# A change to a kernel

A Trainium2 kernel in raw Bass. Each change is traced through the code before it is run; then its result is given, and at the end why.

## The inputs

From the reference program:

~~~python
D_MODEL = 1024
BATCH = 1
SEQ = 256
DEPTH = 1
HEAD_DIM = 64
N_BRANCHES = 4
BRANCH_WIDTH = D_MODEL // 4
A_HEADS = BRANCH_WIDTH // HEAD_DIM
A_PATTERNS = ((128, 1), (512, 4), (2048, 16))
A_BLOCK = 128
B_HEADS = BRANCH_WIDTH // HEAD_DIM
B_LATENT = D_MODEL // 16
IDX_HEADS = 8
IDX_DIM = 32
TOPK_MAX = 256
TOPK_DIV = 4
Q_BLOCK = 128
C_HEADS = 4
C_KEY_DIM = 32
C_VAL_DIM = BRANCH_WIDTH // C_HEADS
C_GATE_RANK = 16
C_GATE_TAU = 16.0
C_CHUNK = 64
D_HEADS = 4
D_HEAD_SIZE = BRANCH_WIDTH // D_HEADS
D_DECAY_RANK = 16
D_ICLR_RANK = 16
D_GATE_RANK = 32
D_GN_EPS = 64e-5
D_IN_WIDTH = 3 * BRANCH_WIDTH + D_DECAY_RANK + D_ICLR_RANK + D_GATE_RANK
RPB_BUCKETS = 32
RPB_MAX_DIST = 2048
RPB_HEADS = A_HEADS + B_HEADS
MOE_GROUPS = 4
MOE_PER_GROUP = 8
MOE_EXPERTS = MOE_GROUPS * MOE_PER_GROUP
MOE_TOPK = 2
MOE_HIDDEN = 256
DN_ALPHA = (2 * DEPTH) ** 0.25
DN_BETA = (8 * DEPTH) ** -0.25
LN_EPS = 1e-5
IN_WIDTH = sum(w for _, w in IN_SPLITS)
DEPTH_2 = 2
GRID_W = 64
def setup_inputs(seed=0):
    out = dict(first_inputs(seed))
    for name, value in second_inputs(seed + 1).items():
        if name != "x":
            out[name + "_2"] = value
    return out
def setup_inputs(seed=0):
    import zlib
    import numpy as np
    out = dict(_drawn_inputs(seed))
    spreads = {}
    factors = {'b_kv_gain': 5.534,
     'c_a_up': 2.863,
     'c_norm_gain': 4.887,
     'd_w2': 4.626,
     'd_a0': 6.289,
     'd_k_k': 8.0,
     'd_k_a': 4.491,
     'd_gn_w': 6.473,
     'd_gn_b': 8.0,
     'ln_b': 3.063,
     'router_g_bias': 8.0,
     'router_e_bias': 7.97,
     'ctx_2': 5.646,
     'l0_q_gain_2': 8.0,
     'l0_k_gain_2': 8.0,
     'l0_rpb_2': 8.0,
     'l0_ln1_b_2': 2.796,
     'l0_conv_b_2': 8.0,
     'l0_ln2_b_2': 2.796,
     'l1_cq_gain_2': 8.0,
     'l1_ckv_gain_2': 8.0,
     'l1_w_uq_2': 5.625,
     'l1_ln1_b_2': 2.926,
     'l1_conv_b_2': 36.273,
     'l1_ln2_b_2': 2.868}
    for name, (base, spread) in spreads.items():
        noise = np.random.default_rng([zlib.crc32(name.encode()), seed]).standard_normal(out[name].shape)
        drawn = base * np.exp(spread * noise) if base else spread * noise
        out[name] = __import__('jax').numpy.asarray(drawn.astype(out[name].dtype))
    for name, factor in factors.items():
        out[name] = (out[name] * factor).astype(out[name].dtype)
    return out
~~~

## The kernel

This version passes the check below. Parts that the changes do not touch are left out, as marked.

~~~python
import math
from contextlib import ExitStack
import numpy as np
import concourse.bass as bass
# ... lines 5 to 10 stand in the diff
P = 128
D = 1024
KC = D // P
S = 256
NBANK = 8
RING = 6
SPLIT_RING = 3
BLOCKS = 8
TILE = BLOCKS * P
# ... lines 20 to 22 left out
MLA_SCALE = 96 ** -0.5
TAKEN = -3e38
# ... lines 25 to 30 stand in the diff
CH = 64
NCH = S // CH
# ... lines 33 to 44 left out
IN_BLOCKS = ["iq0", "iq1", "ik", "iw", "ckv", "bq0", "bq1", "small", "dr0", "dr1", "dk0", "dk1", "dv0", "dv1",
             "cq", "ck", "cv0", "cv1", "cg0", "cg1", "aq0", "aq1", "ak0", "ak1", "av0", "av1"]
# ... lines 47 to 53 stand in the diff
    first, at = {}, 0
    for name, n in order:
# ... lines 56 to 70 stand in the diff
        out[name] = (at, n)
        at += n
# ... lines 73 to 88 left out
def build(nc, wall, consts, params, xin, ctxin, rpb_pad, out):
    first, n_tiles, stage_tiles = stream_plan()
    split_order = [first[st] + n for st in SPLIT for n in range(stage_tiles[st])]
# ... lines 92 to 98 stand in the diff
        return t
    with ExitStack() as ctx:
        def sb(name, shape, dtype=F32):
            return ctx.enter_context(nc.sbuf_tensor(name, shape, dtype))
# ... lines 103 to 105 left out
        def sem(name):
            if name not in sems:
                sems[name] = ctx.enter_context(nc.semaphore(name))
            return sems[name]
        ring = sb("ring", [P, RING, TILE])
        w_hi = sb("w_hi", [P, SPLIT_RING, TILE], F32R)
        w_lo = sb("w_lo", [P, SPLIT_RING, TILE], F32R)
# ... lines 113 to 115 left out
        XC = sb("XC", [P, KC, 2 * S])
# ... lines 117 to 119 left out
        BIGR = as_f32r("BIG_f32r", 3 * 4096)
# ... lines 121 to 124 left out
        SV = sb("SV", [P, 96])
        arena_n = 17472
        AR = sb("AR", [P, arena_n])
        ARR = as_f32r("AR_f32r", arena_n)
        ps = [ctx.enter_context(nc.psum_tensor(f"bank{b}", [P, 512], F32))[:, :] for b in range(NBANK)]
        def c_(name):
            o, n = CONST[name]
            return con[:, o:o + n]
# ... lines 133 to 138 left out
            def take_f32r(self, *shape):
                return self.take(*shape, region=self.region_f32r)
# ... lines 141 to 153 left out
        X1 = XC[:, :, 0:S]
# ... lines 155 to 213 left out
        def ln_bufs(n):
            z = Z[:, 0:KC * n].rearrange("p (k t) -> p k t", k=KC)
# ... lines 216 to 233 stand in the diff
        kb = a2.take(4, 512)
        V0 = a2.take(4, 640)
# ... lines 236 to 263 left out
        y1_hi, y1_lo = [BIGR[:, o:o + 2048].rearrange("p (k t) -> p k t", k=KC) for o in (8192, 10240)]
# ... lines 265 to 271 stand in the diff
        w_free = sem("ring_slots_freed")
        w_high = sem("weight_high_parts")
        w_split = sem("weight_tiles_split")
        w_used = sem("split_tiles_used")
# ... lines 276 to 326 left out
        plan = []
        def add(*names):
            plan.extend(names)
# ... lines 330 to 346 left out
        plan.append("ALL_BANKS")
# ... lines 348 to 354 stand in the diff
            + [("l0in", m) for m in range(7, 13)] + [("rope0", m) for m in range(5)] \
# ... lines 356 to 359 left out
        for half, chunks in enumerate((range(UP_A), range(UP_A, FF))):
# ... lines 361 to 369 left out
        for half, chunks in enumerate((range(UP_A), range(UP_A, FF))):
# ... lines 371 to 374 left out
        job, at, uses = {}, 0, [0] * NBANK
        moe_uses = None
        turn = NBANK
        for name in plan:
# ... lines 379 to 381 left out
            if name == "ALL_BANKS":
# ... lines 383 to 388 left out
                continue
# ... lines 390 to 398 stand in the diff
            at += 1
        def bank(eng, name):
            b, use = job[name]
            eng.wait_ge(bank_ready[b], use)
            return ps[b]
        def evacuated(eng, name):
            b, use = job[name]
            eng.wait_ge(bank_free[b], use)
        def frees(ins, name):
            ins.then_inc(bank_free[job[name][0]], 1)
        def bc(ap, n):
            return ap.unsqueeze(1).broadcast_to([ap.shape[0], n, ap.shape[1]])
        block = ctx.enter_context(nc.Block())
        @block.sync
        def _(sp):
            for t in range(RING):
                if t == 1:
# ... lines 416 to 437 stand in the diff
                sp.dma_start(out[k], X1[:, k, :]).then_inc(sem("stored"), 16)
            sp.wait_ge(sem("stored"), 16 * KC)
        @block.gpsimd
        def _(gp_):
            evacuated(gp_, "t5")
            gp_.dma_start(scr_t5, rows8[0:8, :].unsqueeze(1).broadcast_to([8, 16, 512])).then_inc(sem("t5_rows"), 16)
            gp_.wait_ge(sem("t5_rows"), 16)
            for i in range(2):
                for a in range(8):
                    src = bass.AP(scr_t5.tensor, 255 - P * i - 16 * a, [[511, 16], [16 * 512, 8], [1, S]])
                    gp_.dma_start(bias1[16 * a:16 * a + 16, :, i, :], src).then_inc(sem("bias1"), 16)
# ... lines 449 to 460 stand in the diff
                        src = bass.AP(scr_na.tensor, h * CH * 896 + (3 - 2 * i - r) * P + 63,
# ... lines 462 to 474 stand in the diff
                if use > 1:
                    pe.wait_ge(bank_free[b], use - 1)
                return ps[b]
            def mm(o, lhsT, rhs, start=True, stop=True, done=None, **kw):
                ins = nc.tensor.matmul(o, lhsT, rhs, start=start, stop=stop, **kw)
                note(ins, done)
            def note(ins, done):
                if done is not None:
                    ins.then_inc(bank_ready[job[done][0]], 1)
                elif state["pending"] is not None:
                    ins.then_inc(*state["pending"])
                    state["pending"] = None
            def release():
                if state["held"]:
                    free = w_used if state["tile"] in split_at else w_free
                    more = 0
                    if state["pending"] is not None:
                        assert state["pending"][0] is free
                        more = state["pending"][1]
                    state["pending"] = (free, state["held"] + more)
                    state["held"] = 0
            def tile(stage, n):
                t = first[stage] + n
                if t != state["tile"]:
# ... lines 499 to 501 left out
                    if t in split_at:
                        pe.wait_ge(w_split, split_at[t] + 1)
                    else:
                        pe.wait_ge(w_ready[t % RING], 16 * (t // RING + 1))
# ... lines 506 to 509 left out
            def hold(stage, n0, n):
                ws = [tile(stage, n0)]
                for q in range(1, n):
                    t = first[stage] + n0 + q
                    if q < n - 1:
                        pe.wait_ge(w_ready[t % RING], 16 * (t // RING + 1))
# ... lines 516 to 518 left out
            def held_last():
                pe.wait_ge(w_ready[state["tile"] % RING], 16 * (state["tile"] // RING + 1))
# ... lines 521 to 527 left out
            def split_product(o, w, blk, x_hi, x_lo, start, stop, done=None, **kw):
                cs = slice(blk * P, (blk + 1) * P)
                split_sum(o, (w[0][:, cs], w[1][:, cs]), (x_hi, x_lo), start, stop, done, **kw)
# ... lines 531 to 538 left out
            def transpose(o, i, ident, done=None):
                note(nc.tensor.transpose(o, i, ident), done)
# ... lines 541 to 791 left out
                        w = tile("merge", m * 5 + n)
# ... lines 793 to 798 left out
                    w = tile("merge", m * 5 + 4)
# ... lines 800 to 811 left out
            pe.wait_ge(sem("ln_out"), KC)
            router = p_("router").rearrange("p (k n) -> p k n", k=KC)
            for t in range(2):
                b = open_(("rt", t))
# ... lines 816 to 871 stand in the diff
            for kind, n in L0_ORDER:
# ... lines 873 to 882 left out
                elif n == 5:
                    b = open_(("l0in", n))
                    w = tile("l0in", n)
                    for t in range(4):
                        ts = slice(t * P, (t + 1) * P)
                        for k in range(KC):
                            cs = slice(k * P, (k + 1) * P)
                            last = t == 3 and k == KC - 1
# ... lines 891 to 897 left out
                w = tile("l0in", 14 + k // 2)
# ... lines 899 to 910 left out
            for m in range(KC):
                b = open_(("l0out", m))
                split_linear(("l0out", m), "l0out", m * KC, KC, (y0_hi, y0_lo), b, None if m else (sem("y_split"), 0))
# ... lines 914 to 953 left out
                        split_product(b[:, q * S:(q + 1) * S], tile("l1uq", n // BLOCKS), n % BLOCKS, cq_hi[:, k, :],
                                      cq_lo[:, k, :], k == 0, k == 5,
                                      bank_ready[job[("uq", m)][0]] if q and k == 5 else None)
# ... lines 957 to 987 left out
        def _(act):
            seq = [0]
            chain = sem("act_seq")
            def step(ins, name=None):
                if name is None:
                    seq[0] += 1
                    ins.then_inc(chain, 1)
                    act.wait_ge(chain, seq[0])
                else:
                    counts[name] = counts.get(name, 0) + 1
                    ins.then_inc(sem(name), 1)
                    act.wait_ge(sem(name), counts[name])
            counts = {}
            def tell(ins, name):
                counts[name] = counts.get(name, 0) + 1
                ins.then_inc(sem(name), 1)
# ... lines 1004 to 1086 left out
            act.wait_ge(w_ready[3], 16)
# ... lines 1088 to 1206 left out
            act.wait_ge(sem("merged"), KC)
            tell(f(mg_hi[:, KC - 1, :], mergedT[:, KC - 1, :], ACT.Copy), "merged_high")
# ... lines 1209 to 1264 stand in the diff
                h_high(512, 0)(k)
            for n in range(18):
# ... lines 1267 to 1284 left out
                src = b.rearrange("p (a b) -> p a b", a=4) if n == 5 else b[:, :]
# ... lines 1286 to 1318 left out
                def hidden_high(j):
                    act.wait_ge(sem("ff_raw"), l * FF + j + 1)
                    tell(f(u_hi[:, j % HF, 0:n], u_raw[:, j % 2, 0:n], ACT.Copy), "ff_high")
# ... lines 1322 to 1382 left out
        def _(dve):
# ... lines 1384 to 1388 left out
            def low(i, t, r_need):
                dve.wait_ge(w_high, r_need)
                V.tensor_tensor(w_lo[:, i % SPLIT_RING, :], ring[:, t % RING, :],
                                w_hi[:, i % SPLIT_RING, :].bitcast(F32), ALU.subtract).then_inc(w_split, 1)
            def feed(stage, n):
                t = first[stage] + n
                end = split_at[min(t + SPLIT_RING, run_end(t + 1 if t >= 0 else 1)) - 1] + 1
                for i in range(fed[0], end):
                    low(i, split_order[i], i + 1)
                fed[0] = max(fed[0], end)
            def rest(o, x, high):
                return V.tensor_tensor(o, x, high.bitcast(F32), ALU.subtract)
            def step(ins, name=None):
                if name is None:
                    seq[0] += 1
                    ins.then_inc(chain, 1)
                    dve.wait_ge(chain, seq[0])
                else:
                    counts[name] = counts.get(name, 0) + 1
                    ins.then_inc(sem(name), 1)
                    dve.wait_ge(sem(name), counts[name])
            def tell(ins, name):
                counts[name] = counts.get(name, 0) + 1
                ins.then_inc(sem(name), 1)
# ... lines 1413 to 1713 left out
            for m in range(KC):
# ... lines 1715 to 1731 left out
                     "gates_used")
# ... lines 1733 to 1738 stand in the diff
                frees(V.scalar_tensor_tensor(z[:, m, :], X1[:, m, :], ALPHA1, b[:, 0:S], ALU.mult, ALU.add),
# ... lines 1740 to 1743 left out
            def first_max(t, vals, m, eq, incl, oh, w):
                step(V.tensor_scalar(eq, vals, m, None, ALU.is_equal))
# ... lines 1746 to 1762 stand in the diff
                frees(V.tensor_tensor(lg[:, t, :], b[:, 0:36], p_("router_bias"), ALU.add), ("rt", t))
# ... lines 1764 to 1766 left out
                R = [rt[:, t, n, :] for n in range(12)]
# ... lines 1768 to 1776 left out
                step(V.scalar_tensor_tensor(R[5], R[8], 4 * NEG, R[5], ALU.mult, ALU.add))
# ... lines 1778 to 1829 stand in the diff
                step(V.tensor_copy(SV[0:1, 54:55], z[0:1, m, 0:1]), "mean_in")
            feed("l0in", 0)
            layer_norm("b", S, 1e-5)
            def modulate(l, q, n, which):
# ... lines 1834 to 1836 left out
                def chunk(k):
                    if k < KC:
                        dve.wait_ge(sem("ln_out"), nth(which) + (min(2 * k + 2, KC) if which == "b" else k + 1))
# ... lines 1840 to 1943 left out
            def hidden_low(l, j, n):
                dve.wait_ge(sem("ff_high"), l * FF + j + 1)
                tell(rest(u_lo[:, j % HF, 0:n], u_raw[:, j % 2, 0:n], u_hi[:, j % HF, 0:n]), "ff_split")
# ... lines 1947 to 1978 left out
            feed("l1uq", stage_tiles["l1uq"] - 1)
# ... lines 1980 to 1994 left out
            for k in range(KC):
                dve.wait_ge(sem("ln_out"), nth("f") + k + 1)
# ... lines 1997 to 1999 left out
    def put(name, a, rows=P):
# ... lines 2001 to 2004 left out
    half = np.arange(P) // 64
# ... lines 2006 to 2011 left out
    pos = np.arange(S)
# ... lines 2013 to 2056 left out
        for half in range(2):
# ... lines 2058 to 2061 left out
def lay_out(v):
    f32 = np.float32
    def blocks(w, order="mk"):
        kk, mm = w.shape
        b = w.reshape(kk // P, P, mm // P, P)
        b = b.transpose(2, 0, 1, 3) if order == "mk" else b.transpose(0, 2, 1, 3)
        return b.reshape(-1, P, P)
    def tiles(bl):
        n = -(-len(bl) // BLOCKS)
        if len(bl) < n * BLOCKS:
            bl = np.concatenate([bl, np.zeros((n * BLOCKS - len(bl), P, P), f32)])
        return bl.reshape(n, BLOCKS, P, P).transpose(0, 2, 1, 3).reshape(n, P, TILE)
# ... lines 2074 to 2091 left out
    parts = [w1]
# ... lines 2093 to 2096 left out
    mg = np.concatenate([gt.transpose(1, 0, 2, 3, 4).reshape(KC, 32, P, P),
                         br.transpose(1, 0, 2, 3, 4).reshape(KC, 8, P, P)], 1).reshape(-1, P, P)
# ... lines 2099 to 2106 stand in the diff
    parts.append(w[:, 1792:].reshape(4, 2, P, 512).transpose(0, 2, 1, 3).reshape(4, P, TILE))
# ... lines 2108 to 2110 left out
    def ff(l):
        up = tiles(blocks(v[f"l{l}_w_up_2"]).reshape(2, FF, KC, P, P).transpose(1, 0, 2, 3, 4).reshape(-1, P, P))
        down = v[f"l{l}_w_down_2"]
# ... lines 2114 to 2123 left out
    for which in (1, 0):
        parts.append(ukv[:, :, :, which, :].reshape(2, P, TILE))
# ... lines 2126 to 2132 stand in the diff
        a = np.asarray(a, f32)
        par[r0:r0 + a.shape[0], o:o + a.shape[1]] = a
# ... lines 2135 to 2170 left out
    rows = np.zeros((34, 8), f32)
# ... lines 2172 to 2177 left out
    xt = np.ascontiguousarray(v["x"][0].T).reshape(KC, P, S)
# ... lines 2179 to 2191 left out
~~~

## The check

Each version is built for the chip and then run in the instruction-level simulator with its race detector on. The run must end, and the outputs must be finite and agree with the reference within bounds. A version can fail by a data race, a semaphore race, a deadlock, NaN or inf, wrong values, a read of memory that it has not written, or a refusal by the build. The simulator fills memory that was never written with NaN and refuses most reads of bytes that still belong to an earlier tile. The race detector takes semaphore waits and drains, with what follows from them, as order. Queue order serves between TensorE's matmuls and transposes, except in the row-tile case below; on another engine it does not order a compute instruction's write after an earlier compute instruction's read, whatever the distance. It also counts as data races, when nothing orders them, two engines on one PSUM bank and 32-partition quadrant, reads included; two matmuls from different row tiles of one tiling mode into one bank and quadrant; and two Pool instructions in which different Q7 cores both read or both write the same 16 partitions, the cores being counted from each operand's start partition. A wait on an engine's compute instruction covers its earlier compute instructions. Most reads of SBUF or PSUM bytes last written under another tensor's name are refused, padding included.

## Change 1, to the kernel above

~~~diff
--- before.py
+++ after.py
@@ -5,6 +5,7 @@
 from concourse import mybir
 F32 = mybir.dt.float32
 F32R = mybir.dt.float32r
+I32 = mybir.dt.int32
 ALU = mybir.AluOpType
 ACT = mybir.ActivationFunctionType
 AX = mybir.AxisListType
@@ -25,6 +26,10 @@
 ALPHA1 = 2.0 ** 0.25
 ALPHA2 = 4.0 ** 0.25
 EXPERTS = 32
+SLOTS = 64
+EXTRA = 2 * S // (SLOTS + 1)
+MOE_BLOCKS = EXPERTS + EXTRA
+AWAY = 1e4
 FF = 22
 HF = FF // 2
 ADA = 6 * D
@@ -47,7 +52,7 @@
 R_W, R_A, R_G, R_C = 0, 32, 64, 96
 def stream_plan():
     order = [("in", 26), ("ada0", ADA // 128), ("ada1", ADA // 128), ("merge", 40), ("out", 8)]
-    order += [("moe", 6 * EXPERTS)]
+    order += [("moe", 6 * MOE_BLOCKS)]
     order += [("l0in", 18), ("l0out", 8), ("l0upA", 24), ("l0downA", HF), ("l0upB", 20), ("l0downB", HF)]
     order += [("l1in", 9), ("l1uq", 12), ("l1ukv", 4), ("l1out", 8), ("l1upA", 24), ("l1downA", HF), ("l1upB", 20),
               ("l1downB", HF)]
@@ -56,15 +61,15 @@
         first[name] = at
         at += n
     return first, at, dict(order)
-SPLIT = ("in", "merge", "out", "moe", "l0in", "l0out", "l0upA", "l0downA", "l0upB", "l0downB", "l1in", "l1uq", "l1out", "l1upA", "l1downA", "l1upB", "l1downB")
+SPLIT = ("in", "merge", "out", "l0in", "l0out", "l0upA", "l0downA", "l0upB", "l0downB", "l1in", "l1uq", "l1out", "l1upA", "l1downA", "l1upB", "l1downB")
 UP_A = HF + 1
-def moe_tiles():
-    tiles = []
-    for e in range(EXPERTS):
-        tiles += [("gate", e), ("up", e)]
-        if e:
-            tiles.append(("down", e - 1))
-    return tiles + [("down", EXPERTS - 1)]
+def moe_stream():
+    items = []
+    for b in range(MOE_BLOCKS):
+        items += [(b, q) for q in range(4)]
+        if b:
+            items += [(b - 1, 4), (b - 1, 5)]
+    return items + [(MOE_BLOCKS - 1, 4), (MOE_BLOCKS - 1, 5)]
 def columns(items):
     at, out = 0, {}
     for name, n in items:
@@ -92,7 +97,7 @@
     split_at = {t: i for i, t in enumerate(split_order)}
     whole_at = {t: i for i, t in enumerate(t for t in range(n_tiles) if t not in split_at)}
     moe0 = first["moe"]
-    split0 = split_at[moe0]
+    moe1 = moe0 + stage_tiles["moe"]
     def run_end(t):
         while t < n_tiles and (t in split_at) == ((t - 1) in split_at or t == 0):
             t += 1
@@ -216,18 +221,35 @@
             sq = SQ[:, 0:KC * n].rearrange("p (k t) -> p k t", k=KC)
             return z, sq
         aM = Arena(AR, arena_n, 0, ARR)
-        gate_bc = aM.take(EXPERTS, S)
-        m_sg = aM.take(2, 2, S)
-        m_t = aM.take(2, 2, S)
-        mh_hi = aM.take_f32r(2, 2, S)
-        mh_lo = aM.take_f32r(2, 2, S)
+        iota = aM.take(512)
+        ones_row = aM.take(512)
+        later = aM.take(P)
         lg = aM.take(2, 36)
         rt = aM.take(2, 12, 32)
-        gateT = aM.take(S)
+        r_pos = aM.take(2, 2, 32)
+        r_cnt = aM.take(6, 32)
+        r_two = aM.take(4, 2)
+        r_ov = aM.take(3, EXTRA, 32)
+        r_few = aM.take(8, EXTRA)
+        slot_of = aM.take(2, EXTRA)
+        slot_gate = aM.take(2, EXTRA)
+        f_starts = aM.take(MOE_BLOCKS)
+        i_starts = aM.take(MOE_BLOCKS).bitcast(I32)
+        i_experts = aM.take(EXTRA).bitcast(I32)
+        sel = aM.take_f32r(2, 512)
+        Xs = aM.take(KC, 2 * S + SLOTS)
+        Xb = aM.take(2, KC, SLOTS)
+        m_h = aM.take(S)
+        m_sg = aM.take(2, SLOTS)
+        m_hT = aM.take(2, 2, SLOTS)
+        m_y = aM.take(512)
+        m_sel = aM.take(2, 2, 2 * SLOTS)
+        m_selT = aM.take(3, S)
+        assert aM.at <= arena_n - 4160
+        xt_hi = BIGR[:, 8192:10240].rearrange("p (t d) -> p t d", t=2)
+        xt_lo = BIGR[:, 10240:12288].rearrange("p (t d) -> p t d", t=2)
         def in_split(n):
             return [BIGR[:, o:o + KC * n].rearrange("p (k t) -> p k t", k=KC) for o in (8192, 4096)]
-        mx_hi = BIGR[:, 8192:10240].rearrange("p (k t) -> p k t", k=KC)
-        mx_lo = BIGR[:, 10240:12288].rearrange("p (k t) -> p k t", k=KC)
         a2 = Arena(AR, arena_n, 0, ARR)
         Q0 = a2.take(5, 512)
         qb = a2.take(4, 512)
@@ -265,7 +287,6 @@
         tq1 = SQ[:, 3072:4096].rearrange("p (a b) -> p a b", a=2)
         scr_t5 = nc.dram_tensor("t5_rows", [8, 16, 512], F32, kind="Internal").ap()
         scr_na = nc.dram_tensor("na_rows", [8, CH, 896], F32, kind="Internal").ap()
-        scr_gate = nc.dram_tensor("gate_rows", [EXPERTS, S], F32, kind="Internal").ap()
         bank_ready = [sem(f"bank_ready{b}") for b in range(NBANK)]
         bank_free = [sem(f"bank_free{b}") for b in range(NBANK)]
         w_ready = [sem(f"weights_in_slot{s}") for s in range(RING)]
@@ -348,7 +369,8 @@
         for m in range(KC):
             add(("gt", m, 0), ("gt", m, 1), ("br", m, 0), ("br", m, 1))
         add(*[("out1", m) for m in range(KC)], ("mean", "a"), ("var", "a"))
-        add(("rt", 0), ("rt", 1), "BANK4", "gateT")
+        add(("rt", 0), ("rt", 1), *[("xt", t, half) for t in range(2) for half in range(2)], "pos",
+            *[("gx", k) for k in range(KC)])
         plan.append("MOE")
         add(("mean", "b"), ("var", "b"))
         L0_ORDER = [("l0in", m) for m in range(7)] + [("qms", m) for m in range(5)] \
@@ -390,9 +412,6 @@
             if name == "MOE":
                 moe_uses = list(uses)
                 continue
-            if name == "BANK4":
-                at += -(at - 4) % NBANK
-                continue
             b = at % turn
             uses[b] += 1
             job[name] = (b, uses[b])
@@ -416,22 +435,41 @@
                     sp.wait_ge(sem("x_in"), 16)
                 sp.dma_start(ring[:, t, :], wall[t]).then_inc(w_ready[t], 16)
             t = RING
+            pad = stage_tiles["moe"] - 6 * EXPERTS
+            stream = moe_stream()
+            expert = {}
             while t < n_tiles:
                 old = t - RING
                 place = split_at if old in split_at else whole_at
                 freed = w_split if old in split_at else w_free
                 end = min(run_end(old + 1) + RING, n_tiles)
-                rounds = (end - t) // RING
+                for edge in (moe0, moe1):
+                    if t < edge:
+                        end = min(end, edge)
+                in_moe = moe0 <= t < moe1
+                back = pad if t >= moe1 else 0
+                rounds = 0 if in_moe else (end - t) // RING
                 if rounds > 1:
                     with sp.Fori(0, rounds) as r:
                         for q in range(RING):
                             sp.wait_ge(freed, r * RING + (place[old] + q + 1))
-                            sp.dma_start(ring[:, (t + q) % RING, :], wall[r * RING + (t + q)])\
+                            sp.dma_start(ring[:, (t + q) % RING, :], wall[r * RING + (t - back + q)])\
                                 .then_inc(w_ready[(t + q) % RING], 16)
                     t += rounds * RING
                 while t < end:
+                    src = wall[t - back]
+                    if in_moe:
+                        b, q = stream[t - moe0]
+                        if b < EXPERTS:
+                            src = wall[moe0 + 6 * b + q]
+                        else:
+                            n = b - EXPERTS
+                            if n not in expert:
+                                sp.wait_ge(sem("moe_table"), 1)
+                                expert[n] = sp.value_load(i_experts[0:1, n:n + 1], min_val=0, max_val=EXPERTS - 1)
+                            src = wall[expert[n] * 6 + (moe0 + q)]
                     sp.wait_ge(freed, place[t - RING] + 1)
-                    sp.dma_start(ring[:, t % RING, :], wall[t]).then_inc(w_ready[t % RING], 16)
+                    sp.dma_start(ring[:, t % RING, :], src).then_inc(w_ready[t % RING], 16)
                     t += 1
             for k in range(KC):
                 sp.wait_ge(sem("result_chunks"), k + 1)
@@ -449,12 +487,7 @@
             gp_.dma_start(scr_na, bass.AP(rpb_pad.tensor, 0, [[896, 8], [0, CH], [1, 896]])).then_inc(sem("na_rows"), 16)
             gp_.wait_ge(sem("merged"), KC)
             gp_.dma_start(XC[:, :, S:2 * S], ctxin.rearrange("k p t -> p k t")).then_inc(sem("ctx_in"), 16)
-            gp_.wait_ge(sem("gateT_ready"), 1)
-            gp_.dma_start(scr_gate, gateT[0:EXPERTS, :]).then_inc(sem("gate_rows"), 16)
-            gp_.wait_ge(sem("gate_rows"), 16)
-            gp_.dma_start(gate_bc, bass.AP(scr_gate.tensor, 0, [[0, P], [S, EXPERTS], [1, S]])).then_inc(sem("gate_bc"), 16)
             gp_.wait_ge(sem("na_rows"), 16)
-            gp_.wait_ge(sem("moe_hidden"), EXPERTS)
             for h in range(8):
                 for i in range(2):
                     for r in range(2):
@@ -462,13 +495,21 @@
                                       [[895, CH], [P, 4], [1, CH]])
                         dst = na_bias[64 * r:64 * r + 64, h, i, :].rearrange("p (a b) -> p a b", a=4)
                         gp_.dma_start(dst, src).then_inc(sem("na_bias"), 16)
+            gp_.wait_ge(sem("moe_table"), 1)
+            for k in range(KC):
+                evacuated(gp_, ("gx", k))
+            for b in range(MOE_BLOCKS):
+                at = gp_.value_load(i_starts[0:1, b:b + 1], min_val=0, max_val=2 * S)
+                if b >= 2:
+                    gp_.wait_ge(sem("moe_gu"), b - 1)
+                nc.gpsimd.tensor_copy(Xb[:, b % 2, :, :], Xs[:, :, bass.ds(at, SLOTS)]).then_inc(sem("moe_x"), 1)
         @block.tensor
         def _(pe):
             state = {"tile": None, "held": 1, "pending": None, "at": 0}
             def open_(name):
                 b, use = job[name]
                 if b < ADA_BANK or name != "mods" and name[0] != "ada":
-                    while plan[state["at"]] in ("MOE", "BANK4", "ADA_BANKS", "ALL_BANKS"):
+                    while plan[state["at"]] in ("MOE", "ADA_BANKS", "ALL_BANKS"):
                         state["at"] += 1
                     assert plan[state["at"]] == name, (plan[state["at"]], name)
                     state["at"] += 1
@@ -816,56 +857,90 @@
                 for k in range(KC):
                     mm(b[:, 0:36], X1[:, k, t * P:(t + 1) * P], router[:, k, :], k == 0, k == KC - 1,
                        ("rt", t) if k == KC - 1 else None)
-            release()
-            pe.wait_ge(sem("x_split"), KC)
-            def split_tile(n, r=None, last=False):
-                i = split0 + n
-                pe.wait_ge(w_split, i + 1 if r is None else r * 12 + (i + 1))
-                state["pending"] = (w_used, 1)
-                return w_hi[:, i % SPLIT_RING, :], w_lo[:, i % SPLIT_RING, :]
-            def hidden(e_par, base, r=None):
-                for part in range(2):
-                    b = ps[2 * e_par + part]
-                    for m in range(2):
-                        n = base + 2 * part + m
-                        w = split_tile(n, r)
-                        if n == 0:
-                            state["pending"] = None
-                        for k in range(KC):
-                            split_product(b[:, m * S:(m + 1) * S], w, k, mx_hi[:, k, :], mx_lo[:, k, :],
-                                          k == 0, k == KC - 1,
-                                          sem("moe_gate" if part == 0 else "moe_up") if m == 1 and k == KC - 1 else None)
-            def down(e_par, base, r=None, last=False):
+            for t in range(2):
+                for half in range(2):
+                    b = open_(("xt", t, half))
+                    for c in range(4):
+                        transpose(b[:, c * P:(c + 1) * P], X1[:, 4 * half + c, t * P:(t + 1) * P], ident,
+                                  ("xt", t, half) if c == 3 else None)
+            picked = lambda t: rt[:, t, 1, :]
+            b = open_("pos")
+            pe.wait_ge(sem("rt_picked"), 2)
+            mm(b[:, 0:32], later, picked(0))
+            mm(b[:, 32:64], later, picked(1), True, False)
+            mm(b[:, 32:64], c_("ones"), picked(0), False, True)
+            mm(b[:, 64:96], c_("ones"), picked(0), True, False)
+            mm(b[:, 64:96], c_("ones"), picked(1), False, True, "pos")
+            for t in range(2):
+                for half in range(2):
+                    evacuated(pe, ("xt", t, half))
+            pe.wait_ge(sem("sel_ready"), 2)
+            for k in range(KC):
+                b = open_(("gx", k))
+                for n, (t, part) in enumerate((t, part) for t in range(2) for part in (xt_hi, xt_lo)):
+                    mm(b, part[:, t, k * P:(k + 1) * P], sel[:, t, :], n == 0, n == 3, ("gx", k) if n == 3 else None)
+            def moe_up(n):
+                pe.wait_ge(sem("moe_x"), n + 1)
+                for k in range(KC):
+                    w = tile("moe", tile_at[n, k // 2])
+                    for half in range(2):
+                        c0 = (k % 2) * 512 + half * S
+                        ins = nc.tensor.matmul(ps[0][64 * half:64 * half + 64, 0:S], Xb[:, n % 2, k, :], w[:, c0:c0 + S],
+                                               start=k == 0, stop=k == KC - 1, tile_position=(0, 64 * half))
+                        if k == KC - 1 and half:
+                            ins.then_inc(sem("moe_gu"), 1)
+                        else:
+                            note(ins, None)
+            def moe_down(n):
+                pe.wait_ge(sem("moe_hid"), n + 1)
                 for k in range(2):
-                    w = split_tile(base + k, r)
-                    for m in range(KC):
-                        split_product(ps[4 + m // 2][:, (m % 2) * S:(m % 2 + 1) * S], w, m, mh_hi[:, e_par, k, :],
-                                      mh_lo[:, e_par, k, :], False, last and k == 1 and m % 2 == 1,
-                                      sem("moe_down") if k == 1 and m == KC - 1 else None, skip_group_check=True)
-            assert job["gateT"][0] >= 4 and len({job[("rt", t)][0] for t in range(2)} & {0, 1}) == 0
-            for bb in range(2):
-                pe.wait_ge(bank_free[bb], moe_uses[bb])
-            hidden(0, 0)
-            b = open_("gateT")
-            for t in range(2):
-                pe.wait_ge(sem("gate_ready"), t + 1)
-                transpose(b[0:EXPERTS, t * P:(t + 1) * P], rt[:, t, 11, :], ident, "gateT" if t else None)
-            for bb in range(2, NBANK):
+                    w = tile("moe", tile_at[n, 4 + k])
+                    for half in range(2):
+                        ins = nc.tensor.matmul(ps[2][64 * half:64 * half + 64, :], m_hT[:, n % 2, k, :],
+                                               w[:, half * 512:half * 512 + 512], start=k == 0, stop=k == 1,
+                                               tile_position=(0, 64 * half))
+                        if k and half:
+                            ins.then_inc(sem("moe_y"), 1)
+                        else:
+                            note(ins, None)
+            def moe_scatter(n):
+                pe.wait_ge(sem("moe_selT"), n + 1)
+                pe.wait_ge(sem("moe_y_out"), n + 1)
+                for c in range(4):
+                    for half in range(2):
+                        m = 4 * half + c
+                        r = slice(64 * half, 64 * half + 64)
+                        ins = nc.tensor.matmul(ps[4 + m // 2][:, (m % 2) * S:(m % 2 + 1) * S], m_y[r, c * P:(c + 1) * P],
+                                               m_selT[r, n % 3, :], start=False,
+                                               stop=n == MOE_BLOCKS - 1 and m % 2 == 1,
+                                               skip_group_check=True, tile_position=(64 * half, 0))
+                        if c == 3 and half:
+                            ins.then_inc(sem("moe_out"), 1)
+            tile_at = {item: i for i, item in enumerate(moe_stream())}
+            for bb in range(NBANK):
                 pe.wait_ge(bank_free[bb], moe_uses[bb])
             for bb in range(4):
                 mm(ps[4 + bb][:, :], c_("zeros"), con[:, 0:512], True, False, skip_group_check=True)
-            with pe.Fori(0, (EXPERTS - 2) // 2) as r:
-                for s in range(2):
-                    hidden((1 + s) % 2, 4 + 6 * s, r)
-                    pe.wait_ge(sem("moe_hidden"), r * 2 + (s + 1))
-                    down(s % 2, 8 + 6 * s, r)
-            end = 4 + 6 * (EXPERTS - 2)
-            hidden(1, end)
-            pe.wait_ge(sem("moe_hidden"), EXPERTS - 1)
-            down(0, end + 4)
-            pe.wait_ge(sem("moe_hidden"), EXPERTS)
-            down(1, end + 6, last=True)
-            state["tile"], state["held"] = first["moe"] + stage_tiles["moe"] - 1, 1
+            for n in range(MOE_BLOCKS + 2):
+                if n < MOE_BLOCKS:
+                    moe_up(n)
+                if n >= 2:
+                    moe_scatter(n - 2)
+                if n < MOE_BLOCKS:
+                    pe.wait_ge(sem("moe_h"), n + 1)
+                    if n:
+                        pe.wait_ge(sem("moe_hid"), n)
+                    for c in range(2):
+                        ins = nc.tensor.transpose(ps[1][:, c * P:(c + 1) * P], m_h[:, c * P:(c + 1) * P], ident)
+                    ins.then_inc(sem("moe_tr"), 1)
+                    pe.wait_ge(sem("moe_sel"), n + 1)
+                    if n:
+                        pe.wait_ge(sem("moe_selT"), n)
+                    for t in range(2):
+                        ins = nc.tensor.transpose(ps[3][:, t * P:(t + 1) * P], m_sel[:, n % 2, t, :], ident)
+                    ins.then_inc(sem("moe_st"), 1)
+                if 1 <= n <= MOE_BLOCKS:
+                    moe_down(n - 1)
             pe.wait_ge(sem("z_written"), KC)
             norm_sums("b", S)
             x = in_split(512)
@@ -1209,56 +1284,24 @@
             for m in range(KC):
                 feed("out", m)
             layer_norm("a", S, "ln1g", "ln1b", lambda k: X1[:, k, :])
-            feed("moe", 0)
-            for k in range(KC):
-                act.wait_ge(sem("ln_out"), k + 1)
-                tell(f(mx_hi[:, k, :], X1[:, k, :], ACT.Copy), "x_high")
-            def highs(c, n, r=None):
-                for i in range(c, c + n):
-                    need = 16 * ((moe0 + i) // RING + 1)
-                    act.wait_ge(w_ready[(moe0 + i) % RING], need if r is None else r * (16 * 12 // RING) + need)
-                    q = split0 + i
-                    if q >= SPLIT_RING:
-                        act.wait_ge(w_used, q - SPLIT_RING + 1 if r is None else r * 12 + (q - SPLIT_RING + 1))
-                    f(w_hi[:, q % SPLIT_RING, :], ring[:, (moe0 + i) % RING, :], ACT.Copy).then_inc(w_high, 1)
             for t in range(2):
-                if t:
-                    highs(3, 1)
+                for half in range(2):
+                    tell(f(xt_hi[:, t, half * 512:(half + 1) * 512], bank(act, ("xt", t, half)), ACT.Copy), "xt_high")
                 act.wait_ge(sem("rt_neg"), t + 1)
                 tell(f(rt[:, t, 0, 0:4], lg[:, t, 0:4], ACT.Exp, bias=SV[:, 16 + t:17 + t],
                        accum_out=SV[:, 20 + t:21 + t]), "rt_gexp")
                 act.wait_ge(sem("rt_diff"), t + 1)
                 tell(f(SV[:, 32 + t:33 + t], SV[:, 28 + t:29 + t], ACT.Exp), "rt_eexp")
-            frees(f(gateT[0:EXPERTS, :], bank(act, "gateT")[0:EXPERTS, 0:S], ACT.Copy), "gateT")
-            evacuated(act, "gateT")
-            tell(f(SV[0:1, 40:41], gateT[0:1, 0:1], ACT.Copy), "gateT_ready")
-            def silu(par_, n):
-                act.wait_ge(sem("moe_gate"), n + 1)
-                f(m_sg[:, par_, :, :], ps[2 * par_].rearrange("p (a b) -> p a b", a=2), ACT.Silu)\
+            for k in range(0, KC, 2):
+                frees(f(Xs[:, k, 0:512], bank(act, ("gx", k)), ACT.Copy), ("gx", k))
+            for n in range(MOE_BLOCKS):
+                act.wait_ge(sem("moe_gu"), n + 1)
+                f(m_h, ps[0][:, 0:S], ACT.Copy).then_inc(sem("moe_h"), 1)
+                act.wait_ge(sem("moe_tr"), n + 1)
+                f(m_sg, ps[1][:, 0:S].rearrange("p (c q s) -> p c q s", c=2, q=2)[:, :, 0, :], ACT.Silu)\
                     .then_inc(sem("moe_silu"), 1)
-            def hidden_high(par_, n):
-                act.wait_ge(sem("moe_raw"), n + 1)
-                if not isinstance(n, int) or n >= 2:
-                    act.wait_ge(sem("moe_down"), n - 1)
-                f(mh_hi[:, par_, :, :], m_t[:, par_, :, :], ACT.Copy).then_inc(sem("moe_high"), 1)
-            def expert(par_, n, c, r=None, last=False):
-                hidden_high(1 - par_, n - 1)
-                if c > 4:
-                    highs(c + 2, 2, r)
-                silu(par_, n)
-                highs(c + 4, 2 if last else 4, r)
-            silu(0, 0)
-            highs(4, 4)
-            for e in (1, 2):
-                expert(e % 2, e, 6 * e - 2)
-            with act.Fori(0, (EXPERTS - 4) // 2) as r:
-                for s in range(2):
-                    expert((1 + s) % 2, r * 2 + (3 + s), 16 + 6 * s, r)
-            e = EXPERTS - 1
-            expert(1, e, 6 * e - 2, last=True)
-            hidden_high(1, e)
-            highs(6 * EXPERTS - 2, 2)
-            fed[0] = split0 + 6 * EXPERTS
+                act.wait_ge(sem("moe_st"), n + 1)
+                f(m_selT[:, n % 3, :], ps[3][:, 0:S], ACT.Copy).then_inc(sem("moe_selT"), 1)
             feed("l0in", 0)
             layer_norm("b", S, "ln2g", "ln2b", lambda k: X1[:, k, :])
             for k in range(KC):
@@ -1733,6 +1776,13 @@
                 step(V.tensor_tensor(mergedT[:, m, :], tmpm[:, m % 2, 0, 0, :], tmpm[:, m % 2, 0, 1, :], ALU.add),
                      "merged")
             merged_low(KC - 1)
+            step(V.memset(iota, 1.0))
+            step(V.memset(ones_row, 1.0))
+            step(V.tensor_tensor_scan(iota, ones_row, ones_row, 0.0, ALU.mult, ALU.add))
+            step(V.tensor_tensor(later, c_("ident"), iota[:, 0:P], ALU.mult))
+            step(V.tensor_reduce(r_two[:, 2, 0:1], later, AX.X, ALU.add))
+            step(V.tensor_scalar(later, iota[:, 0:P], r_two[:, 2, 0:1], None, ALU.is_gt))
+            step(V.memset(Xs[:, :, 2 * S:], 0.0))
             for m in range(KC):
                 feed("out", m)
                 b = bank(dve, ("out1", m))
@@ -1746,17 +1796,7 @@
                 step(V.tensor_tensor_scan(incl, c_("scan_ones")[:, 0:w], eq, 0.0, ALU.mult, ALU.max))
                 step(V.tensor_copy(oh[:, 0:1], incl[:, 0:1]))
                 step(V.tensor_tensor(oh[:, 1:w], incl[:, 1:w], incl[:, 0:w - 1], ALU.subtract))
-            feed("moe", 0)
-            for k in range(KC):
-                dve.wait_ge(sem("x_high"), k + 1)
-                tell(rest(mx_lo[:, k, :], X1[:, k, :], mx_hi[:, k, :]), "x_split")
-            def lows(c, n, r=None):
-                for i in range(c, c + n):
-                    q = split0 + i
-                    low(q, moe0 + i, q + 1 if r is None else r * 12 + (q + 1))
             for t in range(2):
-                if t:
-                    lows(3, 1)
                 def sv(n):
                     return SV[:, n + t:n + t + 1]
                 b = bank(dve, ("rt", t))
@@ -1778,52 +1818,98 @@
                 step(V.tensor_reduce(sv(24), R[5], AX.X, ALU.max))
                 first_max(t, R[5], sv(24), R[6], R[7], R[9], 32)
                 step(V.tensor_tensor(sv(28), sv(24), sv(22), ALU.subtract), "rt_diff")
+                step(V.tensor_tensor(rt[:, t, 1, :], R[8], R[9], ALU.add), "rt_picked")
+                for half in range(2):
+                    n = 2 * t + half
+                    hs = slice(half * 512, (half + 1) * 512)
+                    dve.wait_ge(sem("xt_high"), n + 1)
+                    frees(rest(xt_lo[:, t, hs], bank(dve, ("xt", t, half)), xt_hi[:, t, hs]), ("xt", t, half))
+            def over(ap, n):
+                return ap.unsqueeze(2).broadcast_to([P, ap.shape[1], n])
+            cnt, upto, start = r_cnt[:, 0, :], r_cnt[:, 1, :], r_cnt[:, 2, :]
+            more, more_upto = r_cnt[:, 3, :], r_cnt[:, 4, :]
+            b = bank(dve, "pos")
+            pos = b[:, 0:64].rearrange("p (t e) -> p t e", t=2)
+            step(V.tensor_copy(cnt, b[:, 64:96]))
+            step(V.tensor_tensor_scan(upto, c_("scan_ones")[:, 0:32], cnt, 0.0, ALU.mult, ALU.add))
+            step(V.scalar_tensor_tensor(start, upto, 1.0, cnt, ALU.add, ALU.subtract))
+            step(V.tensor_tensor(r_pos[:, 0, :, :], pos, bc(start, 2), ALU.add))
+            for q, hot in enumerate((8, 9)):
+                step(V.tensor_tensor(r_pos[:, 1, :, :], r_pos[:, 0, :, :], rt[:, :, hot, :], ALU.mult))
+                step(V.tensor_reduce(r_two[:, q, :], r_pos[:, 1, :, :], AX.X, ALU.add))
+            for t in range(2):
+                step(V.tensor_scalar(sel[:, t, :], iota, r_two[:, 0, t:t + 1], None, ALU.is_equal))
+                step(V.scalar_tensor_tensor(sel[:, t, :], iota, r_two[:, 1, t:t + 1], sel[:, t, :].bitcast(F32),
+                                            ALU.is_equal, ALU.add), "sel_ready")
+            at_slot = r_pos[:, 0, :, :]
+            frees(V.scalar_tensor_tensor(r_pos[:, 1, :, :], pos, AWAY + 1.0, rt[:, :, 1, :], ALU.add, ALU.mult), "pos")
+            evacuated(dve, "pos")
+            step(V.tensor_scalar(at_slot, r_pos[:, 1, :, :], AWAY, None, ALU.subtract))
+            step(V.tensor_scalar(more, cnt, float(SLOTS), None, ALU.is_gt))
+            for n in range(2, S // SLOTS):
+                step(V.scalar_tensor_tensor(more, cnt, float(n * SLOTS), more, ALU.is_gt, ALU.add))
+            step(V.tensor_tensor_scan(more_upto, c_("scan_ones")[:, 0:32], more, 0.0, ALU.mult, ALU.add))
+            past, hot, prod = r_ov[:, 0, :, :], r_ov[:, 1, :, :], r_ov[:, 2, :, :]
+            nth_ = iota[:, 0:EXTRA]
+            whose, skipped, first_slot, round_, begin = [r_few[:, n, :] for n in range(5)]
+            step(V.tensor_tensor(past, bc(more_upto, EXTRA), over(nth_, 32), ALU.is_lt))
+            step(V.tensor_reduce(whose, past, AX.X, ALU.add))
+            step(V.tensor_tensor(prod, past, bc(more, EXTRA), ALU.mult))
+            step(V.tensor_reduce(skipped, prod, AX.X, ALU.add))
+            step(V.tensor_tensor(prod, past, bc(cnt, EXTRA), ALU.mult))
+            step(V.tensor_reduce(first_slot, prod, AX.X, ALU.add))
+            step(V.tensor_tensor(round_, nth_, skipped, ALU.subtract))
+            step(V.scalar_tensor_tensor(begin, round_, float(SLOTS), first_slot, ALU.mult, ALU.add))
+            step(V.tensor_scalar(f_starts[:, EXPERTS:], begin, 2.0 * S, None, ALU.min))
+            step(V.tensor_scalar(f_starts[:, 0:EXPERTS], start, 1.0, None, ALU.subtract))
+            step(V.tensor_copy(i_starts, f_starts))
+            step(V.tensor_scalar(r_few[:, 5, :], whose, EXPERTS - 1.0, None, ALU.min))
+            step(V.tensor_copy(i_experts, r_few[:, 5, :]), "moe_table")
+            for k in range(1, KC, 2):
+                frees(V.tensor_copy(Xs[:, k, 0:512], bank(dve, ("gx", k))), ("gx", k))
+            for t in range(2):
+                def sv(n):
+                    return SV[:, n + t:n + t + 1]
+                R = [rt[:, t, n, :] for n in range(12)]
                 dve.wait_ge(sem("rt_gexp"), t + 1)
                 dve.wait_ge(sem("rt_eexp"), t + 1)
                 step(V.tensor_scalar(sv(34), sv(32), 1.0, sv(20), ALU.add, ALU.mult))
                 step(V.reciprocal(sv(36), sv(34)))
                 step(V.scalar_tensor_tensor(R[10], R[9], sv(32), R[8], ALU.mult, ALU.add))
-                step(V.tensor_scalar(R[11], R[10], sv(36), None, ALU.mult), "gate_ready")
-            def gated_hidden(par_, n):
-                dve.wait_ge(sem("moe_silu"), n + 1)
-                V.tensor_tensor(m_t[:, par_, :, :], m_sg[:, par_, :, :], gate_of(n), ALU.mult)\
-                    .then_inc(sem("moe_gated"), 1)
-            def raw_hidden(par_, n):
-                dve.wait_ge(sem("moe_gated"), n + 1)
-                dve.wait_ge(sem("moe_up"), n + 1)
-                V.tensor_tensor(m_t[:, par_, :, :], m_t[:, par_, :, :],
-                                ps[2 * par_ + 1].rearrange("p (a b) -> p a b", a=2), ALU.mult)\
-                    .then_inc(sem("moe_raw"), 1)
-            def hidden_low(par_, n):
-                dve.wait_ge(sem("moe_high"), n + 1)
-                rest(mh_lo[:, par_, :, :], m_t[:, par_, :, :], mh_hi[:, par_, :, :]).then_inc(sem("moe_hidden"), 1)
-            def gate_of(e):
-                rows = gate_bc[:, e:e + 1, :] if isinstance(e, int) else gate_bc[:, bass.ds(e, 1), :]
-                return rows.broadcast_to([P, 2, S])
-            def expert(par_, n, c, r=None, last=False):
-                hidden_low(1 - par_, n - 1)
-                if c > 4:
-                    lows(c + 2, 2, r)
-                gated_hidden(par_, n)
-                lows(c + 4, 2, r)
-                raw_hidden(par_, n)
-                if not last:
-                    lows(c + 6, 2, r)
-            lows(4, 4)
-            dve.wait_ge(sem("gate_bc"), 16)
-            gated_hidden(0, 0)
-            raw_hidden(0, 0)
-            for e in (1, 2):
-                expert(e % 2, e, 6 * e - 2)
-            with dve.Fori(0, (EXPERTS - 4) // 2) as r:
-                for s in range(2):
-                    expert((1 + s) % 2, r * 2 + (3 + s), 16 + 6 * s, r)
-            e = EXPERTS - 1
-            expert(1, e, 6 * e - 2, last=True)
-            hidden_low(1, e)
-            lows(6 * EXPERTS - 2, 2)
-            fed[0] = split0 + 6 * EXPERTS
-            dve.wait_ge(sem("moe_down"), EXPERTS)
+                step(V.tensor_scalar(R[11], R[10], sv(36), None, ALU.mult))
+            def selection(n):
+                if n >= 2:
+                    dve.wait_ge(sem("moe_st"), n - 1)
+                for t in range(2):
+                    if n < EXPERTS:
+                        where, gate = at_slot[:, t, n:n + 1], rt[:, t, 11, n:n + 1]
+                    else:
+                        where, gate = slot_of[:, t, n - EXPERTS:n - EXPERTS + 1], slot_gate[:, t, n - EXPERTS:n - EXPERTS + 1]
+                    ins = V.tensor_scalar(m_sel[:, n % 2, t, :].rearrange("p (a b) -> p a b", a=2),
+                                          bc(iota[:, 0:SLOTS], 2), where, gate, ALU.is_equal, ALU.mult)
+                ins.then_inc(sem("moe_sel"), 1)
+            selection(0)
+            selection(1)
+            step(V.tensor_scalar(r_few[:, 6, :], whose, 1.0, None, ALU.add))
+            step(V.tensor_tensor(hot, bc(iota[:, 0:32], EXTRA), over(r_few[:, 6, :], 32), ALU.is_equal))
+            for t in range(2):
+                step(V.tensor_tensor(prod, hot, bc(at_slot[:, t, :], EXTRA), ALU.mult))
+                step(V.tensor_reduce(slot_of[:, t, :], prod, AX.X, ALU.add))
+                step(V.scalar_tensor_tensor(slot_of[:, t, :], round_, -float(SLOTS), slot_of[:, t, :], ALU.mult, ALU.add))
+                step(V.tensor_tensor(prod, hot, bc(rt[:, t, 11, :], EXTRA), ALU.mult))
+                step(V.tensor_reduce(slot_gate[:, t, :], prod, AX.X, ALU.add))
+            for n in range(MOE_BLOCKS + 1):
+                if n < MOE_BLOCKS:
+                    dve.wait_ge(sem("moe_silu"), n + 1)
+                    V.tensor_tensor(m_hT[:, n % 2, :, :], m_sg,
+                                    ps[1][:, 0:S].rearrange("p (c q s) -> p c q s", c=2, q=2)[:, :, 1, :], ALU.mult)\
+                        .then_inc(sem("moe_hid"), 1)
+                if n:
+                    dve.wait_ge(sem("moe_y"), n)
+                    V.tensor_copy(m_y, ps[2]).then_inc(sem("moe_y_out"), 1)
+                if n + 2 < MOE_BLOCKS:
+                    selection(n + 2)
+            dve.wait_ge(sem("moe_out"), MOE_BLOCKS)
             for m in range(KC):
                 step(V.scalar_tensor_tensor(z[:, m, :], X1[:, m, :], ALPHA1, ps[4 + m // 2][:, (m % 2) * S:(m % 2 + 1) * S],
                                             ALU.mult, ALU.add), "z_written")
@@ -2099,8 +2185,9 @@
     parts.append(tiles(mg))
     parts.append(tiles(blocks(v["w_out"][0])))
     moe = {"gate": v["moe_w_gate"][0], "up": v["moe_w_up"][0], "down": v["moe_w_down"][0]}
-    parts.append(np.concatenate([tiles(blocks(moe[kind][e], "km" if kind == "down" else "mk"))
-                                 for kind, e in moe_tiles()]))
+    gu = np.stack([moe["gate"].reshape(EXPERTS, 4, 2, P, 256), moe["up"].reshape(EXPERTS, 4, 2, P, 256)], 4)
+    gu = gu.transpose(0, 1, 3, 2, 4, 5).reshape(EXPERTS, 4, P, TILE)
+    parts.append(np.concatenate([gu, moe["down"].reshape(EXPERTS, 2, P, TILE)], 1).reshape(-1, P, TILE))
     w = v["l0_w_in_2"]
     qa = w[:, 0:512].reshape(D, 2, 4, 64).transpose(0, 2, 1, 3).reshape(D, 512)
     parts.append(tiles(blocks(np.concatenate([qa, w[:, 512:1792]], 1))))
@@ -2126,7 +2213,7 @@
     parts.append(tiles(blocks(v["l1_w_out_2"])))
     parts += ff(1)
     wall = np.concatenate(parts)
-    assert wall.shape[0] == stream_plan()[1], (wall.shape, stream_plan()[1], [x.shape[0] for x in parts])
+    assert wall.shape[0] == stream_plan()[1] - 6 * EXTRA, (wall.shape, stream_plan()[1], [x.shape[0] for x in parts])
     par = np.zeros((P, NPARAM), f32)
     def put(name, a, r0=0):
         o, n = PARAM[name]
~~~

### Trace

1. Hunks in order.
- Imports and constants: I32; SLOTS 64, EXTRA = 512//65 = 7, MOE_BLOCKS = 39, AWAY 1e4.
- `stream_plan`, `SPLIT`, `moe_stream`: the moe stage becomes 234 unsplit tiles, counted by `w_free` instead of `w_split`/`w_used`.
- Arena `aM`: a new list of buffers (iota, Xs, Xb, m_*, tables); xt_hi/xt_lo lie in BIGR 8192..12288.
- scr_gate goes; the bank plan gains four xt, pos and eight gx entries and loses BANK4 and gateT.
- SP: moe tiles get their own source rows, and the extra blocks an expert number from `i_experts`.
- Pool: the gate DMAs and the `moe_hidden` wait go; 39 dynamic copies Xs to Xb come.
- PE: transposes, position counts, gather, then up/down/scatter over banks 0 to 7.
- ACT and DVE: the routing tables, evacuations and block loop.
- `lay_out`: gate/up rows interleaved; the assertion subtracts 42.

2. Arena total: 512+512+128 = 1152; lg 1224; rt 1992; r_pos 2120; r_cnt 2312; r_two 2320; r_ov 2992; r_few 3048; slot tables 3076; f_starts 3115; i_starts 3154; i_experts 3161; sel 4185; Xs 8793; Xb 9817; m_h 10073; m_sg 10201; m_hT 10457; m_y 10969; m_sel 11481; m_selT 12249. The limit 17472-4160 = 13312 holds. `sel` is written and read through ARR only; `xt_hi` through BIGR only.

3. Does the weight stream agree between SP and PE? Items are (0,0..3), (1,0..3), (0,4), (0,5), and so on to (38,4), (38,5). PE runs moe_up(n), then moe_down(n-1): the same order. At t = moe0 SP waits `w_split` for the last six "out" tiles; `run_end(old+1)+RING` gives moe0+6. From moe0+6 the old tile is whole, so `w_free` serves, capped at moe1. After moe1, `back` = 42, which matches 192 stored tiles. Rows `moe0+6*b+q` match four gate/up tiles and two down tiles.

4. Is a ring slot ever not released? A tile becomes pending when the next tile is opened, if `tile` calls `release` in its omitted lines, as other stages need. The next matmul through `note(ins, None)` fires it. In moe_up, each even k with half 0 goes through `note`; in moe_down each half 0 does. The matmuls that carry `moe_gu` or `moe_y` come after those, so nothing pending is skipped. The removed explicit `release()` does not delay the last "out" `w_used`, since `norm_sums("a", S)` has already called `release()`. ACT needs it only at `feed("l0in", 0)`, after the loop, so no cycle results. `fed` needs no jump, since moe tiles left split_at.

5. Bank rotation: rt0, rt1, xt (4), pos and gx0 take eight distinct banks; gx1 returns to rt0's bank and gx7 to pos's. rt, xt and pos are freed before PE passes `sel_ready` and the xt evacuations, or by DVE soon after without needing gx7. ACT and DVE both read an xt bank, but DVE waits `xt_high` n+1 first. No collision and no stall.

6. Are the position sums right? iota is 1..512 by the scan; `later` is m > k, so the pos matmul gives earlier picks. Group two in the bank starts with start=True only after group one is complete, and its add precedes the third start, so the Trainium skill's warning that `first_mm` clears the whole bank × quadrant is met. `start` = exclusive sum + 1, so r_two is a 1-based slot, matching iota. `sel` has two ones per token; gx gives Xs columns 0..511 fully. The tail 512..575 is memset, and a start is at most 512, so a 64-wide read ends at 576.

7. Extra blocks: expert counts 65, 129, 193 give 1, 2, 3 extras; seven suffice, as each extra uses at least 64 more tokens beyond an initial 65. `whose` counts experts with more_upto < j. For j past the total, whose = 32, `hot` is empty, the gate is 0 and begin is clamped to 512; the expert is clamped to 31. For a valid j, begin = past counts + 64·round. Slot = at_slot - 64·round. Unpicked tokens sit at -10000. The values are right.

8. Block loop, n = 0. Pool copies Xb[0], moe_x 1; PE writes ps[0] partitions 0-63 and 64-127 by two column tiles, different quadrants. moe_gu 1; ACT copies to m_h, moe_h 1; two transposes into ps[1], moe_tr 1; ACT Silu; DVE product, moe_hid 1. selT goes through ps[3].
Gate and up halves: transposing [128, 128] gives columns 0-63 gate and 64-127 up, matching `(c q s)`.

9. Middle trip n = 20. ps[0]: PE had waited moe_h 20 before moe_up(20). ps[1]: waits moe_hid 20, which follows moe_silu 20, so both readers are done. ps[3]: waits moe_selT 20. ps[2]: moe_down(19) follows scatter(18), which waited moe_y_out 19. m_y: DVE waits moe_y 20, and that matmul follows scatter(18) on PE. m_selT[20%3] is overwritten after moe_st 21, later than scatter(17) and even scatter(18). m_hT[0]: DVE waited moe_y 19, so moe_down(18) is done. m_sel: selection(22) waits moe_st 21. Xb[0]: the copy for 20 waits moe_gu 19, so moe_up(18) is done. m_h: ACT had waited moe_tr 20. All closed.

10. Last trips: n = 39 does scatter(37) and moe_down(38); DVE's n = 39 copies it; n = 40 does scatter(38), moe_out 39. DVE waits 39 before z. No wait is short.

11. Could scatter's row tiles meet in one bank? Half 0 gives m 0..3, banks 4 and 5; half 1 gives m 4..7, banks 6 and 7. The row tiles never share a bank. The zeros matmuls set the bits over all 512 columns, so start=False adds onto zero.

12. Late reads of tables: a2's Q0 and qb cover i_starts and i_experts. SP loads an expert before its DMA, PE waits that DMA, and moe_out orders DVE; Pool's load precedes moe_x 39. Closed. Both loads wait `moe_table`, carried by the last table write.

13. Is na_bias now written too early? Only `merged` and `na_rows` stand before it. Its 4096 words plus 64 fit the reserved 4160 if it lies at the arena's end; its placement is left out. Likewise DVE writes iota, `later` and the Xs tail after `merged_low`, while PE may still read mg_hi/mg_lo for "out". Their place is left out, so no overlap is shown.

14. Operand legality: Pool touches SBUF only; each DVE operation has at most one PSUM tensor; matmul writes go to PSUM; pointer scalars are fp32. The 39 register loads on Pool are not shown to exceed anything.

15. No printed line gives a fault. The riskiest new accesses are the early arena writes and the earlier na_bias DMA. The `aM.at <= arena_n - 4160` assertion closes the aM side of the second; prior occupants stay unseen. In the loop the tightest is m_y, closed by `dve.wait_ge(sem("moe_y"), n)`. The forecast is a pass, with a data race as the remaining risk.

Verdict before the run: it passes the check (chance of passing: 73 in 100).

### Result

The version passed the check. It also gave the right result on a Trainium2 chip.

## Why change 1 passed

A near version failed with a data race:

~~~text
PsumBankConflict: PSUM bank conflict (core 0): PE WRITE(bank1) and the earlier DVE READ(bank1) both use PSUM bank 1, partitions 0-31, and nothing orders them: the earlier instruction is DVE instruction #576 and engine PE is only synchronized with DVE instructions through #561.
Prior Instruction I-17942 : DVE TensorTensor wait:S[moe_silu]>=1 out=[dt.float32@AR_set+10201:[[17472, 128], [1, 128]]] in=[dt.float32@AR_set+10073:[[17472, 128], [1, 128]], dt.float32@bank1_set+64:[[512, 128], [128, 2], [1, 64]]] op=AluOpType.mult  update:S[moe_hid]++1
[cut]
~~~

From that version to this one:

~~~diff
--- before.py
+++ after.py
@@ -929,8 +929,12 @@
                 if n < MOE_BLOCKS:
                     pe.wait_ge(sem("moe_h"), n + 1)
+                    if n:
+                        pe.wait_ge(sem("moe_hid"), n)
                     for c in range(2):
                         ins = nc.tensor.transpose(ps[1][:, c * P:(c + 1) * P], m_h[:, c * P:(c + 1) * P], ident)
                     ins.then_inc(sem("moe_tr"), 1)
                     pe.wait_ge(sem("moe_sel"), n + 1)
+                    if n:
+                        pe.wait_ge(sem("moe_selT"), n)
                     for t in range(2):
                         ins = nc.tensor.transpose(ps[3][:, t * P:(t + 1) * P], m_sel[:, n % 2, t, :], ident)
~~~

The easiest place to break was the reuse of `ps[1]`, a single buffer. PE transposes `m_h` into it; ACT reads it for `ACT.Silu` and DVE reads it for the product that raises `moe_hid`. The wait on `moe_h` n+1 covers ACT's earlier instructions, but not that DVE product. `moe_down(n - 1)` waits `moe_hid` n, yet stands after the transposes of block n. The added `pe.wait_ge(sem("moe_hid"), n)` closes the gap, which is at n = 1: from n = 2 on, `moe_scatter(n - 2)` already waits `moe_y_out` n-1, which DVE raises after that product.

The near version's message fits: the earlier access is the DVE product with `wait:S[moe_silu]>=1`, so block 0. It reads `bank1_set+64`, and PE is synchronized with DVE only through #561, not #576. The PE write is not printed, but in the code the next PE write to bank 1 after block 0's product is block 1's transpose into `ps[1]`. The rule comes from the message and the check's terms: two engines on one bank and quadrant must be ordered. The PSUM page says such a collision is a hardware error.

The second added wait, `moe_selT` n, looks redundant under the checker: ACT's copy for block n-1 precedes the `m_h` copy that raises `moe_h` n+1, and PE waits for that. A version with only one of the two waits was not run. The single `m_sg` also leans on `moe_hid`: ACT rewrites it after `moe_tr` n+1, which now follows DVE's read.

The trace in hindsight. The forecast was right. Step 9 decided it: "waits moe_hid 20, which follows moe_silu 20, so both readers are done".

Step 12 is loose in "a2's Q0 and qb cover i_starts and i_experts": Q0 holds 0 to 2560 and qb 2560 to 4608, so qb alone covers 3115 to 3161.

Step 13 is false in "Only `merged` and `na_rows` stand before it": `evacuated(gp_, "t5")` and the `t5_rows` wait are printed there too. The step rested on left-out placements of `na_bias` and of mg_hi/mg_lo; the pass settles those doubts for this run only.

Step 9's "All closed" passed over `m_sg`, and step 15 ranked m_y tightest, where the near run failed on `ps[1]`.

To carry over. When a single PSUM bank is rewritten each trip of a pipelined loop, list every engine that reads it and check that the writer waits for each reader before the rewrite; a wait placed later in the same trip does not serve.
